# A change to a kernel

A Trainium2 kernel in raw Bass. Each change is traced through the code before it is run; then its result is given, and at the end why.

## The inputs

From the reference program:

~~~python
D_MODEL = 2048
BATCH = 1
SEQ = 512
DEPTH = 1
DEC_BATCH = 8
DEC_SEQ = 8
PAST_LEN = 2048
PAGE_SIZE = 128
MIX_WIDTH = D_MODEL
ATTN_WIDTH = MIX_WIDTH // 2
CONV_DIM = MIX_WIDTH - ATTN_WIDTH
HEAD_DIM = 64
N_HEADS = ATTN_WIDTH // HEAD_DIM
KV_HEADS = 4
Q_PER_KV = N_HEADS // KV_HEADS
KV_WIDTH = KV_HEADS * HEAD_DIM
N_BRANCH = 3
BLOCK = 64
N_SEL = 16
WINDOW = 512
CONV_W = 3
D_FF = 4 * D_MODEL
ALPHA = (2.0 * DEPTH) ** 0.25
BETA = (8.0 * DEPTH) ** -0.25
LN_EPS = 1e-5
Q_BLOCK = 32
NEG = -1e30
FORCED_SCORE = 1e9
PROJ_SPLITS = (ATTN_WIDTH, 2 * KV_WIDTH, 2 * KV_WIDTH, 2 * KV_WIDTH, N_HEADS * N_BRANCH, CONV_DIM, CONV_DIM, CONV_DIM)
PROJ_WIDTH = sum(PROJ_SPLITS)
kernel_name = 'nsa_shortconv_hymba_deepnorm_step'
_drawn_inputs = setup_inputs
def setup_inputs(seed: int = 0) -> dict:
    key = jax.random.key(seed)
    ks = jax.random.split(key, 20)
    nrm = jax.random.normal
    f32 = jnp.float32
    n_pages = PAST_LEN // PAGE_SIZE
    n_pool = (DEC_BATCH * n_pages * 5) // 4
    win_buf = min(WINDOW, PAST_LEN)
    page_table = jax.random.permutation(ks[6], n_pool)[:DEC_BATCH * n_pages].reshape(DEC_BATCH, n_pages).astype(jnp.int32)
    return {
        'x_prompt': nrm(ks[0], (BATCH, SEQ, D_MODEL), f32),
        'x_sample': nrm(ks[1], (DEC_BATCH, DEC_SEQ, D_MODEL), f32),
        'cache_cmp': nrm(ks[2], (DEPTH, n_pool, PAGE_SIZE, 2, KV_HEADS, HEAD_DIM), f32),
        'cache_slc': nrm(ks[3], (DEPTH, n_pool, PAGE_SIZE, 2, KV_HEADS, HEAD_DIM), f32),
        'cache_win': nrm(ks[4], (DEPTH, DEC_BATCH, win_buf, 2, KV_HEADS, HEAD_DIM), f32),
        'state_conv': nrm(ks[5], (DEPTH, DEC_BATCH, CONV_W - 1, CONV_DIM), f32),
        'page_table': page_table,
        'w_in': nrm(ks[7], (DEPTH, D_MODEL, PROJ_WIDTH), f32) * D_MODEL ** -0.5,
        'w_cmp_k': (1.0 + 0.1 * nrm(ks[8], (DEPTH, BLOCK, HEAD_DIM), f32)) / BLOCK,
        'w_cmp_v': (1.0 + 0.1 * nrm(ks[9], (DEPTH, BLOCK, HEAD_DIM), f32)) / BLOCK,
        'conv_w': nrm(ks[10], (DEPTH, CONV_W, CONV_DIM), f32) * CONV_W ** -0.5,
        'w_out': nrm(ks[11], (DEPTH, MIX_WIDTH, D_MODEL), f32) * (MIX_WIDTH ** -0.5 * BETA),
        'ln1_g': 1.0 + 0.02 * nrm(ks[12], (DEPTH, D_MODEL), f32),
        'ln1_b': 0.02 * nrm(ks[13], (DEPTH, D_MODEL), f32),
        'w_mlp1': nrm(ks[14], (DEPTH, D_MODEL, D_FF), f32) * D_MODEL ** -0.5,
        'w_mlp2': nrm(ks[15], (DEPTH, D_FF, D_MODEL), f32) * (D_FF ** -0.5 * BETA),
        'ln2_g': 1.0 + 0.02 * nrm(ks[16], (DEPTH, D_MODEL), f32),
        'ln2_b': 0.02 * nrm(ks[17], (DEPTH, D_MODEL), f32),
    }
def setup_inputs(seed=0):
    import zlib
    import numpy as np
    out = dict(_drawn_inputs(seed))
    spreads = {}
    factors = {'cache_cmp': 6.808,
     'cache_slc': 5.639,
     'w_cmp_k': 8.0,
     'w_cmp_v': 8.0,
     'ln1_g': 2.784,
     'ln1_b': 2.677,
     'ln2_g': 2.906,
     'ln2_b': 2.826}
    for name, (base, spread) in spreads.items():
        noise = np.random.default_rng([zlib.crc32(name.encode()), seed]).standard_normal(out[name].shape)
        drawn = base * np.exp(spread * noise) if base else spread * noise
        out[name] = jnp.asarray(drawn.astype(out[name].dtype))
    for name, factor in factors.items():
        out[name] = (out[name] * factor).astype(out[name].dtype)
    return out
~~~

## The kernel

This version passes the check below. Parts that the changes do not touch are left out, as marked.

~~~python
from contextlib import ExitStack
import numpy as np
import concourse.bass as bass
from concourse import mybir
ALU = mybir.AluOpType
ACT = mybir.ActivationFunctionType
AX = mybir.AxisListType
F32 = mybir.dt.float32
F32R = mybir.dt.float32r
I32 = mybir.dt.int32
U32 = mybir.dt.uint32
P = 128
D = 2048
TP = 512
NB, TS = 8, 8
# ... lines 16 to 21 stand in the diff
HD = 64
G, R = 4, 4
BLK = 64
NBLK = PAST // BLK
PBLK = TP // BLK
# ... lines 27 to 30 left out
EPS = 1e-5
# ... lines 32 to 34 left out
KT = D // P
PT_TOK = TP // P
# ... lines 37 to 40 left out
KV_CMP, KV_SLC, KV_WIN = 0, 4, 8
# ... lines 42 to 60 left out
XU = 4 * (PT_TOK + 1)
UNITS = PT_TOK * G * R
ROWW = 2 * G * HD
class Chain:
    def __init__(self, eng, sem):
        self.eng, self.sem, self.n, self.loop = eng, sem, 0, 0
    def __call__(self, ins):
        ins.then_inc(self.sem, 1)
        self.n += 1
        return self
    def wait(self):
        self.eng.wait_ge(self.sem, self.loop + self.n)
# ... lines 73 to 83 left out
def build(nc, x_prompt, x_sample, cache_cmp, cache_slc, cache_win, state_conv, page_table, w_in, w_cmp_k,
# ... lines 85 to 88 left out
    with ctx:
        def sem(name):
            return ctx.enter_context(nc.semaphore(name))
        base = -(-nc.sbuf_base // 64) * 64
        W0 = base
        A0 = W0 + 6 * 8192
        B0 = A0 + 2 * KT * T * 4
        C0 = B0 + (8 + NKV) * T * 4
        K0 = C0 + KT * T * 4
        fixed = [K0]
        def at(name, offset, shape, dt=F32):
            return nc.alloc_sbuf_tensor_at(name, shape, dt, offset=offset)
        def const(name, shape, dt=F32):
            t = at(name, fixed[0], shape, dt)
            fixed[0] += -(-int(np.prod(shape[1:])) * 4 // 32) * 32
            assert fixed[0] <= nc.sbuf_usable_end, (name, fixed[0], nc.sbuf_usable_end)
            return t
# ... lines 106 to 111 stand in the diff
        gath = [at(f"gath{i}", B0 + 16384 * i, [P, GROW, ROWW]) for i in range(2)]
        wcmp = at("wcmp", B0 + 32768, [P, 2, GROW, HD])
        part = [at(f"part{i}", B0 + 36864 + 2048 * i, [P, ROWW]) for i in range(2)]
        q_t = at("q_t", B0, [P, R, 2, T])
        kv_t = at("kv_t", B0 + 8 * T * 4, [P, NKV, T])
        x_t = at("x_t", C0, [P, KT, T])
        mix = at("mix", C0, [P, KT, T])
        xin = at("xin", C0, [P, T])
# ... lines 120 to 123 left out
        gates0 = at("gates0", C0 + 11264, [P, T])
        st_in = at("st_in", A0, [2 * NB, CONV])
# ... lines 126 to 130 left out
        same = at("same", W0 + 46592, [P, P])
# ... lines 132 to 134 left out
        before = at("before", W0 + 47232, [P, TS])
# ... lines 136 to 167 left out
        assert X0 + 65536 + 4096 <= B0
# ... lines 169 to 172 left out
        assert X0 + 65536 <= B0
        wb = [at(f"wb{i}", W0 + 8192 * (1 - i), [P, WIN // P, ROWW]) for i in range(2)]
        sS = [at("sS0", W0 + 16384, [P, NS_COLS]), at("sS1", B0, [P, NS_COLS])]
        vn = [at(f"vn{i}", B0 + 10304 + 2048 * i, [TS, 2, G * HD]) for i in range(2)]
        kT = [at(f"kT{i}", B0 + 14400 + 4096 * i, [P, 2, 512]) for i in range(2)]
        NPB = 22
        sT = at("sT", B0 + 22592, [P, NPB, P])
        sq_ = [at(f"qb{i}", B0 + 33856 + 1024 * i, [P, 2, P]) for i in range(2)]
        sst = [at(f"sst{i}", B0 + 35904 + 64 * i, [P, 3, 2]) for i in range(2)]
        o_sb = [at(f"o_sb{i}", B0 + 36224 + 512 * i, [P, P]) for i in range(2)]
        smx = [at(f"smx{i}", B0 + 36032 + 64 * i, [P, 8]) for i in range(2)]
        mix_hi = at("mix_hi", A0, [P, KT, T], F32R)
        mix_lo = at("mix_lo", A0 + KT * T * 4, [P, KT, T], F32R)
        h_hi = at("h_hi", A0, [P, KT, T], F32R)
        h_lo = at("h_lo", A0 + KT * T * 4, [P, KT, T], F32R)
        x_r = at("x_r", B0, [P, KT, T])
        h_t = at("h_t", C0, [P, KT, T])
# ... lines 190 to 204 stand in the diff
        pt_i = const("pt_i", [NPAGE // 2, 2 * NB], I32)
        pt_f = const("pt_f", [NPAGE // 2, 2 * NB])
        w_of = const("w_of", [NPAGE // 2, 1])
        spread = const("spread", [NPAGE // 2, P])
        p_of = const("p_of", [P, 1])
        idx = const("idx", [P, NGATH], U32)
        idx1 = [const(f"idx1{i}", [P, 1], U32) for i in range(4)]
        h_sum = const("h_sum", [P, T])
        w_rows = at("w_rows", A0 + 4096, [BLK, 4 * HD])
        wt = const("wt", [P, 2, BLK])
        LN1G, LN1B, LN2G, LN2B, CW = 0, KT, 2 * KT, 3 * KT, 4 * KT
        ps = ctx.enter_context(nc.psum_tensor("ps", [P, 8, 512], F32))
        def banks(a, n, cols):
            return ps[:, a:a + n, 0:cols]
        def flat(a, cols, rows=P):
            return ps[0:rows, a:a + 2, :].rearrange("p b c -> p (b c)")[:, 0:cols]
        x_dram = nc.dram_tensor("x_scratch", [P, KT * T], F32).ap()
# ... lines 222 to 225 left out
        s_par = sem("s_par")
        s_x = [sem(f"s_x{t}") for t in range(PT_TOK + 1)]
        s_asked, s_wcmp, s_pt, s_idx = sem("s_asked"), sem("s_wcmp"), sem("s_pt"), sem("s_idx")
        s_const = sem("s_const")
        s_w = [sem(f"s_w{i}") for i in range(2)]
        s_hi, s_lo, s_gemm, s_acc = sem("s_hi"), sem("s_lo"), sem("s_gemm"), sem("s_acc")
        s_tr = sem("s_tr")
        s_pre = sem("s_pre")
        s_xt, s_xhi, s_xlo, s_xsave = sem("s_xt"), sem("s_xhi"), sem("s_xlo"), sem("s_xsave")
        s_gath = [sem(f"s_gath{i}") for i in range(2)]
        s_idx1, s_gfree, s_part, s_sel, s_cmpv = sem("s_idx1"), sem("s_gfree"), sem("s_part"), sem("s_sel"), sem("s_cmpv")
        s_gate, s_xtd = sem("s_gate"), sem("s_xtd")
        s_wr = sem("s_wr")
        s_kvT, s_kvn, s_kvout = sem("s_kvT"), sem("s_kvn"), sem("s_kvout")
        s_one, s_b, s_a = sem("s_one"), sem("s_b"), sem("s_a")
        s_mask = sem("s_mask")
        s_q, s_qk, s_mx, s_ex, s_sc, s_pt_, s_pe, s_pv, s_of = (sem(n) for n in
            ("s_q", "s_qk", "s_mx", "s_ex", "s_sc", "s_ptr", "s_pe", "s_pv", "s_of"))
        s_sg = [sem(f"s_sg{i}") for i in range(4)]
        s_wb, s_vn = [sem(f"s_wb{i}") for i in range(2)], [sem(f"s_vn{i}") for i in range(2)]
        t_i, t_qb, t_kt, t_ke, t_qk, t_se, t_mx, t_ex, t_sc, t_pt, t_pe, t_pv, t_of = (sem(n) for n in
            ("t_i", "t_qb", "t_kt", "t_ke", "t_qk", "t_se", "t_mx", "t_ex", "t_sc", "t_pt", "t_pe", "t_pv", "t_of"))
        t_oc, t_ot = sem("t_oc"), sem("t_ot")
# ... lines 249 to 255 stand in the diff
        s_zlT, s_zlv, s_zout, s_out = sem("s_zlT"), sem("s_zlv"), sem("s_zout"), sem("s_out")
        block = ctx.enter_context(nc.Block())
        def times_cmp(v, m):
            rows = gath[v][:, :, m * G * HD:(m + 1) * G * HD].rearrange("p j (g d) -> p j g d", g=G)
            return nc.vector.tensor_tensor(rows, rows, wcmp[:, m, :, :].unsqueeze(2).broadcast_to([P, GROW, G, HD]), ALU.mult)
        def fold_rows(v, half, out):
            g = gath[v]
            return nc.vector.tensor_tensor(out, g[:, 0:half, :], g[:, half:2 * half, :], ALU.add)
        @block.sync
        def _(sp):
            for row, ap in ((LN1G, ln1_g), (LN1B, ln1_b), (LN2G, ln2_g), (LN2B, ln2_b)):
                sp.dma_start(pars[row:row + KT, :], ap.rearrange("o (k p) -> (o k) p", p=P)).then_inc(s_par, 16)
            sp.dma_start(pars[CW:CW + 3 * NCONV, :], conv_w.rearrange("o j (c p) -> (o j c) p", p=P)).then_inc(s_par, 16)
# ... lines 269 to 273 left out
            def load(s, halves, it=0):
                if s >= 2 or not isinstance(it, int):
                    sp.wait_ge(s_lo, s - 1 + it)
                for dst, src in halves:
                    sp.dma_start(dst, src).then_inc(s_w[s % 2], 16)
            def by_k(s, src):
                _, kt, n = src.shape
                dst = w_raw[s % 2][:, :].rearrange("p (k n) -> p k n", n=n)
                return [(dst[:, h:h + kt // 2, :], src[:, h:h + kt // 2, :]) for h in (0, kt // 2)]
            def q_halves(s, a, r):
                dst = w_raw[s % 2][:, :].rearrange("p (k gl n) -> p k gl n", gl=2, n=HD)
                return [(dst[:, :, gl, :], w_q_v[:, :, a, gl, r, :]) for gl in range(2)]
# ... lines 286 to 292 left out
            sp.wait_ge(s_tr, XU)
# ... lines 294 to 334 left out
            def load_window(h, i):
# ... lines 336 to 338 left out
                for m, rows in ((0, new_slc[:, :, 1, :]), (1, new_win[WIN - TS:WIN, :, 1, :])):
                    sp.dma_start(vn[h][:, m, :], rows[:, bass.ds(2 * i + h, 1), :].rearrange("t b x -> t (b x)")).then_inc(s_vn[h], 16)
# ... lines 341 to 345 left out
            def out_loads(s, i, u):
                n = bass.ds(i * (2 * P) + u * P, P)
                dst = w_raw[s % 2]
                loads = [(dst[gl * HD:(gl + 1) * HD, 0:CONV].rearrange("p (r a n) -> p r a n", r=R, a=2)[:, :, a, :],
                          w_att_v[a, gl][:, :, n]) for a in range(2) for gl in range(2)]
                return loads + [(dst[:, CONV:2 * CONV].rearrange("p (k n) -> p k n", n=P), w_cnv_v[:, :, n])]
# ... lines 352 to 370 left out
            for n in range(XU):
                q, t = n // (PT_TOK + 1), n % (PT_TOK + 1)
                cols = slice(q * 512, (q + 1) * 512)
                sp.wait_ge(o_cp[n % 2], n // 2 + 1)
                if t < PT_TOK:
                    sp.dma_start(y_prompt[0, t * P:(t + 1) * P, cols], o_rows[t][:, cols]).then_inc(s_out, 16)
                else:
                    sp.dma_start(y_sample.rearrange("b t d -> (b t) d")[:, cols], o_rows[t][0:TN, cols]).then_inc(s_out, 16)
            sp.wait_ge(s_out, 16 * (1 + XU))
            sp.wait_ge(s_zout, 32)
        @block.gpsimd
        def _(pool):
            pc = Chain(pool, s_pool)
# ... lines 384 to 389 stand in the diff
                                       base=0, pattern=[[-1, P]], channel_multiplier=1))
            pc(nc.gpsimd.affine_select(out=sel8[:, :], in_=sel8[:, :], compare_op=ALU.is_ge, fill=0.0,
                                       base=0, pattern=[[-GROW, P // GROW]], channel_multiplier=1))
            pc(nc.gpsimd.affine_select(out=spread[:, :], in_=spread[:, :], compare_op=ALU.is_ge, fill=0.0,
                                       base=0, pattern=[[1, P]], channel_multiplier=-16))
            pc.wait()
            pc(nc.gpsimd.affine_select(out=sel8[:, :], in_=sel8[:, :], compare_op=ALU.is_ge, fill=0.0,
                                       base=GROW - 1, pattern=[[GROW, P // GROW]], channel_multiplier=-1))
            pc(nc.gpsimd.affine_select(out=spread[:, :], in_=spread[:, :], compare_op=ALU.is_ge, fill=0.0,
                                       base=15, pattern=[[-1, P]], channel_multiplier=16))
            pc(nc.gpsimd.iota(p_of[:, :], pattern=[[0, 1]], base=0, channel_multiplier=1,
                              allow_small_or_imprecise_dtypes=True))
            pc(nc.gpsimd.iota(w_of[:, :], pattern=[[0, 1]], base=0, channel_multiplier=1,
# ... lines 403 to 408 stand in the diff
            def cmp_gather(i, v):
                slot = v % 2
                pool.wait_ge(s_gfree, 1 + v + 2 * i)
                nc.gpsimd.tensor_copy(idx1[slot][:, :], idx[:, bass.ds(2 * i + v, 1)]).then_inc(s_idx1, 1)
                pool.wait_ge(s_idx1, 1 + v + 2 * i)
                pool.sem_inc(s_asked, 1)
# ... lines 415 to 421 left out
            pc(nc.gpsimd.memset(tri[:, :, :], 1.0))
            pc(nc.gpsimd.memset(gexp[:, :, :], 0.0))
            pc(nc.gpsimd.memset(kbd[:, :, :], 0.0))
            pc(nc.gpsimd.memset(cbias[:, :, :], 0.0))
            pc.wait()
            pc(nc.gpsimd.affine_select(out=tri[:, :, :], in_=tri[:, :, :], compare_op=ALU.is_ge, fill=0.0,
                                       base=0, pattern=[[-TS, P // TS], [0, TS]], channel_multiplier=1))
            for br in range(3):
                pc(nc.gpsimd.affine_select(out=gexp[:, br, :].rearrange("c (h t) -> c h t", t=TS),
# ... lines 431 to 433 left out
            pc(nc.gpsimd.affine_select(out=cbias[:, :, :], in_=cbias[:, :, :], compare_op=ALU.is_ge, fill=NEG,
                                       base=1 - BLK, pattern=[[P, PT_TOK], [-BLK, PBLK]], channel_multiplier=1))
            pc.wait()
            pc(nc.gpsimd.affine_select(out=tri[:, :, :], in_=tri[:, :, :], compare_op=ALU.is_ge, fill=0.0,
                                       base=-1, pattern=[[TS, P // TS], [1, TS]], channel_multiplier=-1))
            pc.wait()
            pool.sem_inc(s_mask, 1)
            pool.wait_ge(s_gemm, 2 + S_OUT)
            pool.wait_ge(s_cmpv, 2 + NB)
            pc(nc.gpsimd.tensor_copy(cmp_t[:, :, :, :].rearrange("p b m n -> p (b m n)"),
                                     cmp_t0[:, :, :, :].rearrange("p b m n -> p (b m n)")))
            pc(nc.gpsimd.memset(wmask[:, :], 0.0))
            pc(nc.gpsimd.memset(causal[:, :], 0.0))
            pc.wait()
            pc(nc.gpsimd.affine_select(out=causal[:, :], in_=causal[:, :], compare_op=ALU.is_ge, fill=NEG,
                                       base=TP - P, pattern=[[-1, 2 * TP - P]], channel_multiplier=1))
            pc.wait()
            pool.sem_inc(s_mask, 1)
# ... lines 452 to 454 left out
            def seq_gather(h, i):
                for hh in range(2):
# ... lines 457 to 459 left out
                    pool.sem_inc(s_asked, 1)
# ... lines 461 to 478 left out
        def split_lo(dve, s, pairs=0):
            dve.wait_ge(s_hi, s + 1 + 2 * pairs)
            nc.vector.tensor_tensor(w_lo[s % 2][:, :], w_raw[s % 2][:, :], w_hi[s % 2][:, :].bitcast(F32),
                                    ALU.subtract).then_inc(s_lo, 1)
        def acc(s):
            return banks(2 * (s % 2), 2, TH)
        def y_copy(eng, n):
# ... lines 486 to 492 stand in the diff
                nc.vector.tensor_copy(dst, src).then_inc(o_cp[0], 1)
        @block.scalar
        def _(act):
            split_hi(act, S_GATE)
            def x_parts_act(t, n, q):
                act.wait_ge(s_tr, 4 * t + q + 1)
                src = ps[:, q, :].rearrange("p (k c) -> p k c", c=P)[:, :, 0:n]
                cols = bass.ds(t * P, n)
                if q < 3:
                    nc.scalar.activation(x_t[:, 4 * q:4 * q + 4, cols], src, ACT.Copy).then_inc(s_xt, 1)
                nc.scalar.activation(x_hi[:, 4 * q:4 * q + 4, cols], src, ACT.Copy).then_inc(s_xhi, 1)
# ... lines 504 to 520 left out
            nc.scalar.activation(sc[:, :, :], sc[:, :, :], ACT.Exp, scale=SCALE).then_inc(s_a, 1)
# ... lines 522 to 533 left out
            def p_exp(u, r):
                act.wait_ge(s_mx, u + 3 + 16 * r)
                st, n = pst[u % 4], (UNIT_TILE[u % 8] + 1) * P
                for br in range(2):
                    last = nc.scalar.activation(pS[u % 4][:, br, 0:n], pS[u % 4][:, br, 0:n], ACT.Exp,
                                                bias=st[:, 0, br:br + 1], scale=-1.0, accum_out=st[:, 1, br:br + 1])
                last.then_inc(s_ex, 1)
            def p_q(a, r):
                nc.scalar.activation(pq[a][:, :], q_t[:, bass.ds(r, 1), a, 0:TP].rearrange("p r t -> p (r t)"), ACT.Copy, scale=SCALE).then_inc(s_q, 1)
# ... lines 543 to 553 left out
            act.sem_inc(s_pe, 1)
# ... lines 555 to 562 left out
            def k_copy(h, i, c):
# ... lines 564 to 566 left out
                nc.scalar.activation(kT[kp][:, :, :], banks(2 * kp, 2, 512), ACT.Copy).then_inc(t_ke, 1)
            def s_exp(h, i):
                act.wait_ge(t_mx, h + 1 + 2 * i)
                for br, (c0, c1) in enumerate(((0, PAST + TS), (PAST + TS, NS_COLS))):
                    last = nc.scalar.activation(sS[h][:, c0:c1], sS[h][:, c0:c1], ACT.Exp,
                                                bias=sst[h][:, 0, br:br + 1], accum_out=sst[h][:, 1, br:br + 1])
# ... lines 573 to 598 left out
            act.sem_inc(t_ke, 2)
            act.sem_inc(t_pe, 2)
# ... lines 601 to 608 left out
            with act.Fori(0, KT // 2) as i:
                for v in range(2):
                    k = bass.ds(2 * i + v, 1)
                    nc.scalar.activation(mix_hi[:, k, :], mix[:, k, :], ACT.Copy).then_inc(s_mhi, 1)
            split_hi(act, S_OUT + 1)
# ... lines 614 to 638 stand in the diff
                nc.scalar.activation(rl[v][:, :].rearrange("p (h t) -> p h t", h=2), acc(s), ACT.Relu).then_inc(f_rl, 1)
                act.wait_ge(f_f, 2 + v + 1 + 8 * c + 2 * i)
                nc.scalar.activation(f_hi[:, bass.ds(2 * i + v, 1), :], fs[v][:, :], ACT.Copy).then_inc(f_h, 1)
            def chunk_act(c, last):
                with act.Fori(0, CT // 2) as i:
                    for u in range(2):
                        hidden_act(S_MLP + u, u, c, i)
                        split_hi(act, S_MLP + u + 2, 8 * c + i)
                with act.Fori(0, CT // 2 - last) as i:
                    for u in range(2):
                        split_hi(act, S_MLP + CT + u + 2, 8 * c + i)
# ... lines 650 to 658 stand in the diff
            dve.sem_inc(s_acc, 2)
            dve.sem_inc(s_gfree, 2)
            dve.sem_inc(s_cmpv, 2)
            dve.wait_ge(s_par, 7 * 16)
            dve.wait_ge(s_const, 1)
            dc(nc.vector.tensor_copy(pt_f[:, :], pt_i[:, :]))
            dc.wait()
            nc.vector.tensor_scalar(pt_f[:, :], pt_f[:, :], w_of[:, 0:1], None, ALU.subtract).then_inc(s_pt, 1)
            dve.wait_ge(s_pre, 1)
            nc.vector.tensor_scalar(idx[:, :], ps[:, 4, 0:NGATH], 16.0, p_of[:, 0:1], ALU.mult, ALU.add).then_inc(s_idx, 1)
            dve.wait_ge(s_pre, 2)
            dc(nc.vector.tensor_copy(pars_t[:, :], ps[:, 5, 0:88]))
# ... lines 671 to 673 left out
            def x_lo_part(t, n, q):
                src = ps[:, q, :].rearrange("p (k c) -> p k c", c=P)[:, :, 0:n]
                cols = bass.ds(t * P, n)
                dve.wait_ge(s_xhi, 4 * t + q + 1)
                if q == 3:
                    nc.vector.tensor_copy(x_t[:, 4 * q:4 * q + 4, cols], src).then_inc(s_xtd, 1)
                nc.vector.tensor_tensor(x_lo[:, 4 * q:4 * q + 4, cols], src,
                                        x_hi[:, 4 * q:4 * q + 4, cols].bitcast(F32), ALU.subtract).then_inc(s_xlo, 1)
# ... lines 682 to 687 left out
            def pieces(s):
                a = acc(s)
                return [(a[:, 0, :], 0), (a[:, 1, 0:TP - TH], TH), (a[:, 1, TP - TH:TH], TP)]
# ... lines 691 to 693 left out
            dve.wait_ge(s_xlo, XU)
# ... lines 695 to 698 left out
            dve.sem_inc(s_acc, 1)
# ... lines 700 to 703 left out
            def conv_xin(s, it):
# ... lines 705 to 707 left out
                dve.sem_inc(s_acc, 1)
            def conv_z(s, it, c):
                done(s, it)
                for src, t0 in pieces(s):
                    if t0 < TP:
                        dc(nc.vector.tensor_tensor(zpad[:, 2 + t0:2 + t0 + src.shape[1]], src, xin[:, t0:t0 + src.shape[1]], ALU.mult))
                    else:
                        dc(nc.vector.tensor_tensor(sample(zpad, 2, TS), src.rearrange("p (b t) -> p b t", b=NB),
                                                   xin[:, TP:T].rearrange("p (b t) -> p b t", b=NB), ALU.mult))
                dc(nc.vector.tensor_copy(sample(zpad, 0, 2), st_t[:, bass.ds(c, 1), :, :].rearrange("p c b j -> p (c b) j")))
                dc.wait()
                dve.sem_inc(s_acc, 1)
                dc(nc.vector.tensor_copy(zlast[:, bass.ds(c, 1), 0:2].rearrange("p c j -> p (c j)"), zpad[:, TP:TP + 2]))
                dc(nc.vector.tensor_copy(zlast[:, bass.ds(c, 1), 2:2 + 2 * NB].rearrange("p c (b j) -> p (c b) j", b=NB), sample(zpad, TS, 2)))
                taps = [pars_t[:, bass.ds(CW + j * NCONV + c, 1)] for j in range(3)]
                dc(nc.vector.tensor_scalar(fir[:, 0:ZW - 2], zpad[:, 2:ZW], taps[2], None, ALU.mult))
                for j in range(2):
                    dc.wait()
                    dc(nc.vector.scalar_tensor_tensor(fir[:, 0:ZW - 2], zpad[:, j:j + ZW - 2], taps[j], fir[:, 0:ZW - 2], ALU.mult, ALU.add))
            def conv_y(s, it, c):
# ... lines 728 to 730 left out
                for src, t0 in pieces(s):
                    if t0 < TP:
                        dc(nc.vector.tensor_tensor(out[:, t0:t0 + src.shape[1]], src, fir[:, t0:t0 + src.shape[1]], ALU.mult))
                    else:
                        dc(nc.vector.tensor_tensor(out[:, TP:T].rearrange("p (b t) -> p b t", b=NB),
                                                   src.rearrange("p (b t) -> p b t", b=NB), fir_sample(), ALU.mult))
                dc.wait()
                dve.sem_inc(s_acc, 1)
            def compress(i, v):
# ... lines 740 to 750 left out
                dve.sem_inc(s_gfree, 1)
# ... lines 752 to 773 left out
            def keep(dst, s, it):
                done(s, it)
                nc.vector.tensor_copy(dst.rearrange("p (h t) -> p h t", h=2), acc(s)).then_inc(s_acc, 1)
# ... lines 777 to 786 left out
            for m in range(2):
                keep_pair(m)
                dve.wait_ge(s_acc, 2 + S_KV + 2 * m + 2)
                rows = kv_t[:, KV_CMP + 2 * m:KV_CMP + 2 * m + 2, 0:TP].rearrange("p a (n l) -> p a n l", l=BLK)
# ... lines 791 to 822 left out
            dve.sem_inc(s_b, 1)
# ... lines 824 to 848 left out
            nc.vector.tensor_tensor(heads, heads, st1[:, :].unsqueeze(2).broadcast_to([P, PT_TOK * 16, PBLK]), ALU.subtract).then_inc(s_b, 1)
# ... lines 850 to 854 left out
            nc.vector.tensor_tensor(ss[:, :, :], seqs, st3[:, :].unsqueeze(2).broadcast_to([P, NB, NBLK]), ALU.subtract).then_inc(s_b, 1)
# ... lines 856 to 874 left out
            nc.vector.tensor_tensor(heads, heads, st1[:, :].unsqueeze(2).broadcast_to([P, PT_TOK * 16, PBLK]), ALU.mult).then_inc(s_b, 1)
# ... lines 876 to 880 left out
            nc.vector.tensor_tensor(ss[:, :, :], ss[:, :, :], st4[:, :].unsqueeze(2).broadcast_to([P, NB, NBLK]), ALU.mult).then_inc(s_b, 1)
            dve.wait_ge(s_b, 7)
            nc.vector.tensor_tensor(pg[:, :, :], ss[:, :, :], gs[:, 0, :].unsqueeze(2).broadcast_to([P, NB, NBLK]), ALU.mult).then_inc(s_b, 1)
# ... lines 884 to 888 left out
            dve.sem_inc(s_b, 1)
# ... lines 890 to 912 left out
            dve.sem_inc(s_b, 1)
# ... lines 914 to 932 left out
            def p_out(a, r):
                dve.wait_ge(s_pv, 8 * a + 7 + 3 + 16 * r)
                tile = mix[:, bass.ds(2 * r + a, 1), 0:TP].rearrange("p j t -> p (j t)")
                nc.vector.tensor_tensor(tile, tile, ps[:, 6 + a, :], ALU.add).then_inc(s_of, 1)
            dve.sem_inc(s_mx, 2)
            dve.sem_inc(s_of, 2)
# ... lines 939 to 950 left out
            def k_scores(h, i, c):
# ... lines 952 to 954 left out
                if c < 4:
                    hh = c // 2
                    bias = mb[:, bass.ds(2 * i + h, 1), hh * 16:(hh + 1) * 16].rearrange("p b n -> p (b n)")
                    ins = nc.vector.tensor_tensor(sS[h][:, c * 512:(c + 1) * 512].rearrange("p (j n s) -> p j n s", j=4, s=GROW),
                                                  ps[:, 4, :].rearrange("p (j n s) -> p j n s", j=4, s=GROW),
                                                  bias.unsqueeze(1).unsqueeze(3).broadcast_to([P, 4, 16, GROW]), ALU.add)
                elif c == 4:
                    ins = nc.vector.tensor_tensor(sS[h][:, PAST + TS:PAST + TS + WIN], ps[:, 4, :], wmask[:, :], ALU.add)
                else:
                    for m, at_ in enumerate((PAST, PAST + TS + WIN)):
                        ins = nc.vector.tensor_tensor(sS[h][:, at_:at_ + TS], ps[:, 4, m * TS:(m + 1) * TS], nmask[:, m, :], ALU.add)
# ... lines 966 to 976 left out
            def s_scale(h, i):
                st = sst[h]
                for br in range(2):
# ... lines 980 to 982 left out
                    dc(nc.vector.tensor_tensor(st[:, 2, br:br + 1], st[:, 2, br:br + 1], gs[:, 1 + br, bass.ds(2 * i + h, 1)], ALU.mult))
                    dc.wait()
                    for c0 in (0, 512, 1024, 1536) if br == 0 else (PAST + TS,):
                        nc.vector.tensor_scalar(sS[h][:, c0:c0 + 512], sS[h][:, c0:c0 + 512], st[:, 2, br:br + 1], None, ALU.mult).then_inc(t_sc, 1)
                for br, c0 in enumerate((PAST, PAST + TS + WIN)):
                    last = nc.vector.tensor_scalar(sS[h][:, c0:c0 + TS], sS[h][:, c0:c0 + TS], st[:, 2, br:br + 1], None, ALU.mult)
                last.then_inc(t_sc, 1)
            def s_out_add(h, i):
                dve.wait_ge(t_ot, h + 1 + 2 * i)
                for gl in range(2):
                    half = slice(gl * HD, (gl + 1) * HD)
                    tile = mix[half, 0:2 * R, bass.ds(16 * i + TP + TS * h, TS)].rearrange("p (r a) t -> p a r t", a=2)
                    last = nc.vector.tensor_tensor(
                        tile, tile, ps[half, 6, P:2 * P].rearrange("p (a g r t) -> p g a r t", a=2, g=2, r=R)[:, gl], ALU.add)
# ... lines 997 to 1013 left out
            dve.sem_inc(t_se, 1)
            dve.sem_inc(t_of, 1)
# ... lines 1016 to 1022 left out
            with dve.Fori(0, KT // 2) as i:
                for v in range(2):
                    k = bass.ds(2 * i + v, 1)
                    dve.wait_ge(s_mhi, v + 1 + 2 * i)
                    nc.vector.tensor_tensor(mix_lo[:, k, :], mix[:, k, :], mix_hi[:, k, :].bitcast(F32), ALU.subtract).then_inc(s_mlo, 1)
            split_lo(dve, S_OUT + 1)
            dve.wait_ge(s_xr, 16)
            def residual(s, i, u):
                done(s, 2 * i)
                k = bass.ds(2 * i + u, 1)
                nc.vector.scalar_tensor_tensor(h_t[:, k, :].rearrange("p k (h t) -> p (k h) t", h=2),
                                               x_r[:, k, :].rearrange("p k (h t) -> p (k h) t", h=2), ALPHA,
                                               acc(s), ALU.mult, ALU.add).then_inc(s_acc, 1)
            def clear_sum(turn):
                nc.vector.memset(h_sum[:, :], 0.0).then_inc(l_sum, 1)
            def add_up(s, it, turn, k):
                dve.wait_ge(s_acc, s + 3 + it)
                dve.wait_ge(l_sum, (KT + 1) * turn + 1 + k)
                nc.vector.tensor_tensor(h_sum[:, :], h_sum[:, :], h_t[:, bass.ds(k, 1), :].rearrange("p k t -> p (k t)"),
                                        ALU.add).then_inc(l_sum, 1)
            clear_sum(0)
            dve.wait_ge(s_mlo, KT)
            with dve.Fori(0, KT // 2) as i:
                for u in range(2):
# ... lines 1047 to 1082 stand in the diff
                dve.wait_ge(f_l, v + 1 + 8 * c + 2 * i)
                nc.vector.scalar_tensor_tensor(fs[v][:, :].rearrange("p (h t) -> p h t", h=2), acc(s), 0.0,
                                               rl[v][:, :].rearrange("p (h t) -> p h t", h=2), ALU.max, ALU.mult).then_inc(f_f, 1)
                dve.wait_ge(f_f, 2 + v + 1 + 8 * c + 2 * i)
                dve.sem_inc(s_acc, 1)
                dve.wait_ge(f_h, v + 1 + 8 * c + 2 * i)
                nc.vector.tensor_tensor(f_lo[:, bass.ds(2 * i + v, 1), :].rearrange("p k t -> p (k t)"), fs[v][:, :],
                                        f_hi[:, bass.ds(2 * i + v, 1), :].rearrange("p k t -> p (k t)").bitcast(F32), ALU.subtract).then_inc(f_l, 1)
            def add_out(c, i, u, first):
                s = S_MLP + CT + u
                done(s, 16 * c + 2 * i)
                for j in range(2):
                    view = h_t[:, bass.ds(4 * i + 2 * u + j, 1), :].rearrange("p k (h t) -> p (k h) t", h=2)
                    part_ = banks(2 * (s % 2) + 4 * j, 2, TH)
                    if first:
                        ins = nc.vector.scalar_tensor_tensor(view, view, ALPHA, part_, ALU.mult, ALU.add)
                    else:
                        ins = nc.vector.tensor_tensor(view, view, part_, ALU.add)
# ... lines 1101 to 1117 left out
                        add_out(c, CT // 2 - 1, u, first)
                        for j in range(2):
                            add_up(S_MLP + CT + u, 16 * c + CT - 2, 1, KT - 4 + 2 * u + j)
            dve.sem_inc(f_l, 2)
            chunk_dve(0, first=True)
# ... lines 1123 to 1131 stand in the diff
            pe.sem_inc(s_sel, 2)
            pe.wait_ge(s_const, 1)
            pe.wait_ge(s_pt, 1)
            pe.wait_ge(s_wr, 64)
            nc.tensor.matmul(ps[:, 4, 0:NGATH], spread[:, :], pt_f[:, :], start=True, stop=True).then_inc(s_pre, 1)
            nc.tensor.transpose(ps[:, 5, 0:88], pars[:, :], ident[0:88, 0:88])
            for c in range(NCONV):
                last = nc.tensor.transpose(ps[:, 6, c * 16:(c + 1) * 16], st_in[:, c * P:(c + 1) * P], ident[0:2 * NB, 0:2 * NB])
            for m in range(2):
                last = nc.tensor.transpose(ps[:, 7, m * BLK:(m + 1) * BLK], w_rows[:, m * P:(m + 1) * P], ident[0:BLK, 0:BLK])
            last.then_inc(s_pre, 1)
            for t in range(PT_TOK + 1):
                n = P if t < PT_TOK else TN
                pe.wait_ge(s_x[t], 16)
                for q in range(4):
                    if t:
                        pe.wait_ge(s_xlo, 4 * (t - 1) + q + 1)
                    for k in range(4):
                        last = nc.tensor.transpose(ps[:, q, k * P:k * P + n], x_rows[0:n, t, (4 * q + k) * P:(4 * q + k + 1) * P], ident[0:n, 0:n])
                    last.then_inc(s_tr, 1)
            def gemm(s, it, acts, kts=KT, tiles=1, n=P, ready=None, before=0):
# ... lines 1153 to 1156 left out
                for j in range(tiles):
                    out = banks(2 * (s % 2) + 4 * j, 2, TH)
                    for k in range(kts):
# ... lines 1160 to 1162 left out
                        for m, (w, x) in enumerate(((hi, a_hi), (hi, a_lo), (lo, a_hi))):
                            for h in range(2):
                                last = nc.tensor.matmul(out[:, h, :], w[:, at_:at_ + n], x[:, k, h * TH:(h + 1) * TH],
                                                        start=(k == 0 and m == 0), stop=(k == kts - 1 and m == 2))
                last.then_inc(s_gemm, 1)
            pe.wait_ge(s_xlo, XU)
# ... lines 1169 to 1188 left out
            for c in range(NCONV):
                last = nc.tensor.transpose(flat(4, CONV, 2 + 2 * NB)[:, c * P:(c + 1) * P], zlast[:, c, :], ident[:, :])
# ... lines 1191 to 1196 left out
            for t in range(PT_TOK + 1):
# ... lines 1198 to 1200 left out
                for m in range(NKV):
                    last = nc.tensor.transpose(ps[0:n, 3 * (t % 2) + m // 4, (m % 4) * P:(m % 4 + 1) * P],
                                               kv_t[:, m, t * P:t * P + n], ident[:, :])
                last.then_inc(s_kvT, 1)
            pe.wait_ge(s_gate, 2)
            for t in range(PT_TOK):
                last = nc.tensor.transpose(ps[:, 6, t * NG:(t + 1) * NG], gates0[0:NG, t * P:(t + 1) * P], ident[0:NG, 0:NG])
            last.then_inc(s_one, 1)
            pe.wait_ge(s_mask, 1)
            for m in range(3):
                last = nc.tensor.matmul(ps[:, 7, m * TN:(m + 1) * TN], gexp[:, m, :], gates0[0:NG, TP:T], start=True, stop=True)
# ... lines 1212 to 1214 left out
            for a in range(2):
                last = nc.tensor.transpose(ps[0:PBLK, 0, a * P:(a + 1) * P], kc[:, 2 + a, :], ident[:, :])
# ... lines 1217 to 1289 left out
            for first in (t_qk, t_pv, t_pt):
                pe.sem_inc(first, 12)
            pe.sem_inc(s_qk, 1)
            pe.sem_inc(s_pt_, 4)
            pe.sem_inc(s_pv, 2)
# ... lines 1295 to 1307 left out
            def k_turn(h, i, c):
# ... lines 1309 to 1314 left out
                for a in range(2):
                    for j in range(4):
                        src = sg[2 * h + c // 2][:, 4 * (c % 2) + j, a * P:(a + 1) * P] if c < 4 else wb[h][:, j, a * P:(a + 1) * P]
                        last = nc.tensor.transpose(ps[:, 2 * kp + a, j * P:(j + 1) * P], src, ident[:, :])
                last.then_inc(t_kt, 1)
            def k_qk(h, i, c):
# ... lines 1321 to 1325 left out
                for m in range(1 if c < 5 else 2):
                    for a in range(2):
                        rows = slice(a * HD, (a + 1) * HD)
                        if c < 5:
                            last = nc.tensor.matmul(ps[rows, 4, :], sq_[h][:, a, rows], kT[(h + c) % 2][:, a, :], start=True, stop=True)
# ... lines 1331 to 1334 left out
            def s_turn(h, i, g):
# ... lines 1336 to 1338 left out
                if g < 5:
                    for x in range(4):
                        c0 = (4 * g + x) * P + (TS if g == 4 else 0)
                        last = nc.tensor.transpose(ps[:, bank, x * P:(x + 1) * P], sS[h][:, c0:c0 + P], ident[:, :])
                else:
                    for m, c0 in enumerate((PAST, PAST + TS + WIN)):
                        last = nc.tensor.transpose(ps[0:TS, bank, m * P:(m + 1) * P], sS[h][:, c0:c0 + TS], ident[:, :])
                last.then_inc(t_pt, 1)
            def s_pvs(h, i, g):
# ... lines 1348 to 1352 left out
                for x in range(4 if g < 5 else 2):
                    for a in range(2):
                        cols = slice(G * HD + a * P, G * HD + (a + 1) * P)
# ... lines 1356 to 1364 left out
            def o_turn(h, i):
                pe.wait_ge(t_oc, h + 1 + 2 * i)
                nc.tensor.transpose(ps[:, 6, P:2 * P], o_sb[h][:, :], ident[:, :]).then_inc(t_ot, 1)
# ... lines 1368 to 1400 left out
            def norm_pe(turn, steps):
                pe.wait_ge(s_acc, 2 + steps)
                pe.wait_ge(l_sum, (KT + 1) * (turn + 1))
                for h in range(2):
                    last = nc.tensor.matmul(ps[:, 4 + h, 0:TH], means[:, :], h_sum[:, h * TH:(h + 1) * TH], start=True, stop=True)
# ... lines 1406 to 1415 stand in the diff
                    for u in range(2):
                        gemm(S_MLP + u, 0, (h_hi, h_lo), ready=l_lo)
                with pe.Fori(1 if first else 0, CT // 2) as i:
                    for u in range(2):
                        gemm(S_MLP + u, 16 * c + 2 * i, (h_hi, h_lo))
# ... lines 1421 to 1427 left out
            with pe.Fori(1, NCHUNK) as c:
                chunk_pe(c)
            norm_pe(1, END)
            for q in range(4):
# ... lines 1432 to 1441 stand in the diff
_OUTS = [(1, TP, D), (NB, TS, D), (1, 1, TP, 2, G, HD), (1, 1, TP, 2, G, HD), (1, 1, TP, 2, G, HD), (1, 1, 2, CONV),
         (1, NB, TS, 2, G, HD), (1, NB, TS, 2, G, HD), (1, NB, WIN, 2, G, HD), (1, NB, 2, CONV)]
def kernel(**inputs):
    import concourse.bacc as bacc
# ... lines 1446 to 1457 left out
~~~

## The check

Each version is built for the chip and then run in the instruction-level simulator with its race detector on. The run must end, and the outputs must be finite and agree with the reference within bounds. A version can fail by a data race, a semaphore race, a deadlock, NaN or inf, wrong values, a read of memory that it has not written, or a refusal by the build. The simulator fills memory that was never written with NaN and refuses most reads of bytes that still belong to an earlier tile. The race detector takes semaphore waits and drains, with what follows from them, as order. Queue order serves between TensorE's matmuls and transposes, except in the row-tile case below; on another engine it does not order a compute instruction's write after an earlier compute instruction's read, whatever the distance. It also counts as data races, when nothing orders them, two engines on one PSUM bank and 32-partition quadrant, reads included; two matmuls from different row tiles of one tiling mode into one bank and quadrant; and two Pool instructions in which different Q7 cores both read or both write the same 16 partitions, the cores being counted from each operand's start partition. A wait on an engine's compute instruction covers its earlier compute instructions. Most reads of SBUF or PSUM bytes last written under another tensor's name are refused, padding included.

## Change 1, to the kernel above

~~~diff
--- before.py
+++ after.py
@@ -16,6 +16,8 @@
 TN = NB * TS
 T = TP + TN
 TH = T // 2
+TQ = T // 4
+NSQ = 4
 PAGE, NPAGE = 128, 16
 PAST = PAGE * NPAGE
 WIN = 512
@@ -106,6 +108,7 @@
         w_raw = [at(f"w_raw{i}", W0 + 8192 * i, [P, 2048]) for i in range(2)]
         w_hi = [at(f"w_hi{i}", W0 + 8192 * (2 + i), [P, 2048], F32R) for i in range(2)]
         w_lo = [at(f"w_lo{i}", W0 + 8192 * (4 + i), [P, 2048], F32R) for i in range(2)]
+        pars = at("pars", A0 - 512, [88, P])
         x_hi = at("x_hi", A0, [P, KT, T], F32R)
         x_lo = at("x_lo", A0 + KT * T * 4, [P, KT, T], F32R)
         x_rows = at("x_rows", B0, [P, PT_TOK + 1, D])
@@ -190,15 +193,15 @@
         f_hi = at("f_hi", B0, [P, CT, T], F32R)
         f_lo = at("f_lo", B0 + CT * T * 4, [P, CT, T], F32R)
         Y0 = B0 + KT * T * 4
-        sqr = [at(f"sqr{i}", Y0 + 2304 * i, [P, T]) for i in range(2)]
-        rstd = at("rstd", Y0 + 4608, [P, T])
+        sqr = [at(f"sqr{i}", Y0 + 2304 * i, [P, T]) for i in range(NSQ)]
+        rstd = at("rstd", B0, [P, TQ])
         rl = [at(f"rl{i}", Y0 + 2304 * i, [P, T]) for i in range(2)]
         fs = [at(f"fs{i}", Y0 + 4608 + 2304 * i, [P, T]) for i in range(2)]
         o_rows = [at(f"o_rows{i}", A0 + 8192 * i, [P, D]) for i in range(PT_TOK + 1)]
         ident = const("ident", [P, P])
         means = const("means", [P, P])
         sel8 = const("sel8", [P, P // GROW])
-        pars = const("pars", [88, P])
+        pick = const("pick", [P, P])
         pars_t = const("pars_t", [P, 88])
         st_t = const("st_t", [P, NCONV, NB, 2])
         zlast = const("zlast", [P, NCONV, 2 + 2 * NB])
@@ -249,7 +252,7 @@
         s_mhi, s_mlo, s_xr = sem("s_mhi"), sem("s_mlo"), sem("s_xr")
         l_mean, l_sub, l_sq, l_acc, l_eps, l_sd, l_mul, l_aff, l_lo = (sem(n) for n in
             ("l_mean", "l_sub", "l_sq", "l_acc", "l_eps", "l_sd", "l_mul", "l_aff", "l_lo"))
-        l_sum = sem("l_sum")
+        l_sum, l_rep, s_pick = sem("l_sum"), sem("l_rep"), sem("s_pick")
         f_rl, f_f, f_h, f_l = sem("f_rl"), sem("f_f"), sem("f_h"), sem("f_l")
         o_tr, o_cp = sem("o_tr"), [sem(f"o_cp{i}") for i in range(2)]
         s_dve, s_pool = sem("s_dve"), sem("s_pool")
@@ -384,6 +387,7 @@
             pc(nc.gpsimd.memset(ident[:, :], 0.0))
             pc(nc.gpsimd.memset(means[:, :], 1.0 / D))
             pc(nc.gpsimd.memset(sel8[:, :], 1.0))
+            pc(nc.gpsimd.memset(pick[:, :], 0.0))
             pc(nc.gpsimd.memset(spread[:, :], 1.0))
             pc.wait()
             pc(nc.gpsimd.affine_select(out=ident[:, :], in_=ident[:, :], compare_op=ALU.not_equal, fill=1.0,
@@ -403,6 +407,10 @@
                               allow_small_or_imprecise_dtypes=True))
             pc.wait()
             pool.sem_inc(s_const, 1)
+            for q in range(4):
+                pc(nc.gpsimd.memset(pick[32 * q:32 * q + 1, :], 1.0))
+                pc.wait()
+            pool.sem_inc(s_pick, 1)
             pool.wait_ge(s_tr, XU)
             pool.wait_ge(s_idx, 1)
             pool.wait_ge(s_wcmp, 32)
@@ -486,7 +494,7 @@
             q, t = n // (PT_TOK + 1), n % (PT_TOK + 1)
             rows = P if t < PT_TOK else TN
             eng.wait_ge(o_tr, n + 1)
-            dst, src = o_rows[t][0:rows, q * 512:(q + 1) * 512], ps[0:rows, n % 8, :]
+            dst, src = o_rows[t][0:rows, q * 512:(q + 1) * 512], ps[0:rows, n % 4, :]
             if n % 2:
                 nc.scalar.activation(dst, src, ACT.Copy).then_inc(o_cp[1], 1)
             else:
@@ -614,25 +622,25 @@
             with act.Fori(0, KT // 2 - 1) as i:
                 for u in range(2):
                     split_hi(act, S_OUT + 2 + u, i)
+            nc.scalar.activation(pt_f[:, 0:1], w_of[:, 0:1], ACT.Sqrt)
             split_hi(act, S_MLP)
             split_hi(act, S_MLP + 1)
-            def norm_act(turn, b0, split):
-                with act.Fori(0, KT // 2) as i:
-                    for v in range(2):
-                        act.wait_ge(l_sub, KT * turn + v + 1 + 2 * i)
-                        act.wait_ge(l_acc, KT * turn + v + 1 + 2 * i)
-                        nc.scalar.activation(sqr[v][:, :], h_t[:, bass.ds(2 * i + v, 1), :].rearrange("p k t -> p (k t)"), ACT.Square).then_inc(l_sq, 1)
+            def norm_act(turn):
+                with act.Fori(0, KT // NSQ) as i:
+                    for v in range(NSQ):
+                        act.wait_ge(l_sub, KT * turn + v + 1 + NSQ * i)
+                        act.wait_ge(l_acc, KT * turn + v + 1 + NSQ * i)
+                        nc.scalar.activation(sqr[v][:, :], h_t[:, bass.ds(NSQ * i + v, 1), :].rearrange("p k t -> p (k t)"), ACT.Square).then_inc(l_sq, 1)
                 act.wait_ge(l_eps, 2 * turn + 1)
                 nc.scalar.activation(rstd[:, :], rstd[:, :], ACT.Sqrt).then_inc(l_sd, 1)
-                with act.Fori(0, KT // 2) as i:
-                    for v in range(2):
-                        k = bass.ds(2 * i + v, 1)
-                        act.wait_ge(l_mul, KT * turn + v + 1 + 2 * i)
-                        bias = pars_t[:, bass.ds(b0 + 2 * i + v, 1)]
-                        if split:
-                            nc.scalar.activation(h_hi[:, k, :], h_t[:, k, :], ACT.Identity, bias=bias)
-                        nc.scalar.activation(h_t[:, k, :], h_t[:, k, :], ACT.Identity, bias=bias).then_inc(l_aff, 1)
-            norm_act(0, LN1B, True)
+            norm_act(0)
+            with act.Fori(0, KT // 2) as i:
+                for v in range(2):
+                    k = bass.ds(2 * i + v, 1)
+                    act.wait_ge(l_mul, v + 1 + 2 * i)
+                    bias = pars_t[:, bass.ds(LN1B + 2 * i + v, 1)]
+                    nc.scalar.activation(h_hi[:, k, :], h_t[:, k, :], ACT.Identity, bias=bias)
+                    nc.scalar.activation(h_t[:, k, :], h_t[:, k, :], ACT.Identity, bias=bias).then_inc(l_aff, 1)
             def hidden_act(s, v, c, i):
                 act.wait_ge(s_gemm, s + 3 + 16 * c + 2 * i)
                 act.wait_ge(f_f, v + 1 + 8 * c + 2 * i)
@@ -650,9 +658,14 @@
             with act.Fori(0, NCHUNK - 1) as c:
                 chunk_act(c, 0)
             chunk_act(NCHUNK - 1, 1)
-            norm_act(1, LN2B, False)
-            for n in range(1, XU, 2):
-                y_copy(act, n)
+            norm_act(1)
+            for q in range(5):
+                for k in range(4 * q, 4 * q + 4) if q < 4 else ():
+                    act.wait_ge(l_mul, KT + k + 1)
+                    nc.scalar.activation(h_t[:, k, :], h_t[:, k, :], ACT.Identity, bias=pars_t[:, LN2B + k:LN2B + k + 1]).then_inc(l_aff, 1)
+                for n in range((PT_TOK + 1) * (q - 1), (PT_TOK + 1) * q) if q else ():
+                    if n % 2:
+                        y_copy(act, n)
         @block.vector
         def _(dve):
             dc = Chain(dve, s_dve)
@@ -1047,36 +1060,34 @@
                     residual(S_OUT + u, i, u)
                     add_up(S_OUT + u, 2 * i, 0, 2 * i + u)
                     split_lo(dve, S_OUT + u + 2, i)
-            def norm_dve(turn, g0, split):
+            def norm_dve(turn):
                 dve.wait_ge(l_mean, turn + 1)
                 with dve.Fori(0, KT // 2) as i:
                     for v in range(2):
                         k = bass.ds(2 * i + v, 1)
                         view = h_t[:, k, :].rearrange("p k (h t) -> p (k h) t", h=2)
                         nc.vector.tensor_tensor(view, view, banks(4, 2, TH), ALU.subtract).then_inc(l_sub, 1)
-                dve.wait_ge(l_acc, 2 + KT * (turn + 1))
-                nc.vector.tensor_scalar(rstd[:, :].rearrange("p (h t) -> p h t", h=2), banks(6, 2, TH), EPS, None, ALU.add).then_inc(l_eps, 1)
+                dve.wait_ge(l_acc, NSQ + KT * (turn + 1))
+                nc.vector.tensor_scalar(rstd[:, :], ps[:, 6, 0:TQ], EPS, None, ALU.add).then_inc(l_eps, 1)
                 dve.wait_ge(l_sd, turn + 1)
                 nc.vector.reciprocal(rstd[:, :], rstd[:, :]).then_inc(l_eps, 1)
-                dve.wait_ge(l_eps, 2 * turn + 2)
-                def scale(k):
-                    view = h_t[:, bass.ds(k, 1), :].rearrange("p k t -> p (k t)")
-                    nc.vector.scalar_tensor_tensor(view, view, pars_t[:, bass.ds(g0 + k, 1)], rstd[:, :], ALU.mult, ALU.mult).then_inc(l_mul, 1)
-                def low(k):
-                    dve.wait_ge(l_aff, k + 1)
-                    tile = bass.ds(k, 1)
-                    nc.vector.tensor_tensor(h_lo[:, tile, :], h_t[:, tile, :], h_hi[:, tile, :].bitcast(F32), ALU.subtract).then_inc(l_lo, 1)
-                scale(0)
-                scale(1)
-                with dve.Fori(0, KT // 2 - 1) as i:
-                    for v in range(2):
-                        scale(2 * i + v + 2)
-                        if split:
-                            low(2 * i + v)
-                if split:
-                    low(KT - 2)
-                    low(KT - 1)
-            norm_dve(0, LN1G, True)
+                dve.wait_ge(l_rep, turn + 1)
+            def scale(k, g0):
+                view = h_t[:, bass.ds(k, 1), :].rearrange("p k (q t) -> p (k q) t", q=4)
+                nc.vector.scalar_tensor_tensor(view, view, pars_t[:, bass.ds(g0 + k, 1)], banks(4, 4, TQ), ALU.mult, ALU.mult).then_inc(l_mul, 1)
+            def low(k):
+                dve.wait_ge(l_aff, k + 1)
+                tile = bass.ds(k, 1)
+                nc.vector.tensor_tensor(h_lo[:, tile, :], h_t[:, tile, :], h_hi[:, tile, :].bitcast(F32), ALU.subtract).then_inc(l_lo, 1)
+            norm_dve(0)
+            scale(0, LN1G)
+            scale(1, LN1G)
+            with dve.Fori(0, KT // 2 - 1) as i:
+                for v in range(2):
+                    scale(2 * i + v + 2, LN1G)
+                    low(2 * i + v)
+            low(KT - 2)
+            low(KT - 1)
             dve.sem_inc(f_f, 2)
             def hidden_dve(s, v, c, i):
                 dve.wait_ge(f_rl, v + 1 + 8 * c + 2 * i)
@@ -1123,9 +1134,13 @@
             with dve.Fori(1, NCHUNK - 1) as c:
                 chunk_dve(c)
             chunk_dve(NCHUNK - 1, last=True)
-            norm_dve(1, LN2G, False)
-            for n in range(0, XU, 2):
-                y_copy(dve, n)
+            norm_dve(1)
+            for q in range(6):
+                for k in range(4 * q, 4 * q + 4) if q < 4 else ():
+                    scale(k, LN2G)
+                for n in range((PT_TOK + 1) * (q - 2), (PT_TOK + 1) * (q - 1)) if q > 1 else ():
+                    if n % 2 == 0:
+                        y_copy(dve, n)
         @block.tensor
         def _(pe):
             pe.sem_inc(s_gemm, 2)
@@ -1406,10 +1421,17 @@
                 last.then_inc(l_mean, 1)
                 for k in range(KT):
                     pe.wait_ge(l_sq, KT * turn + k + 1)
-                    for h in range(2):
-                        last = nc.tensor.matmul(ps[:, 6 + h, 0:TH], means[:, :], sqr[k % 2][:, h * TH:(h + 1) * TH], start=(k == 0), stop=(k == KT - 1))
+                    for q in range(4):
+                        last = nc.tensor.matmul(ps[32 * q:32 * q + 32, 6, 0:TQ], means[:, 0:32], sqr[k % NSQ][:, q * TQ:(q + 1) * TQ],
+                                                start=(k == 0), stop=(k == KT - 1), tile_position=(0, 32 * q))
                     last.then_inc(l_acc, 1)
-            pe.sem_inc(l_acc, 2)
+                pe.wait_ge(s_pick, 1)
+                pe.wait_ge(l_eps, 2 * turn + 2)
+                for q in range(4):
+                    rows = slice(32 * q, 32 * q + 32)
+                    last = nc.tensor.matmul(ps[:, 4 + q, 0:TQ], pick[rows, :], rstd[rows, :], start=True, stop=True)
+                last.then_inc(l_rep, 1)
+            pe.sem_inc(l_acc, NSQ)
             norm_pe(0, S_MLP)
             def chunk_pe(c, first=False):
                 if first:
@@ -1432,10 +1454,10 @@
                 pe.wait_ge(l_aff, KT + 4 * q + 4)
                 for t in range(PT_TOK + 1):
                     n, rows = (PT_TOK + 1) * q + t, P if t < PT_TOK else TN
-                    if n >= 8:
-                        pe.wait_ge(o_cp[n % 2], (n - 8) // 2 + 1)
+                    if n >= 4:
+                        pe.wait_ge(o_cp[n % 2], (n - 4) // 2 + 1)
                     for k in range(4):
-                        last = nc.tensor.transpose(ps[0:rows, n % 8, k * P:(k + 1) * P], h_t[:, 4 * q + k, t * P:t * P + rows], ident[:, :])
+                        last = nc.tensor.transpose(ps[0:rows, n % 4, k * P:(k + 1) * P], h_t[:, 4 * q + k, t * P:t * P + rows], ident[:, :])
                     last.then_inc(o_tr, 1)
 _INS = ["x_prompt", "x_sample", "cache_cmp", "cache_slc", "cache_win", "state_conv", "page_table", "w_in",
         "w_cmp_k", "w_cmp_v", "conv_w", "w_out", "ln1_g", "ln1_b", "w_mlp1", "w_mlp2", "ln2_g", "ln2_b"]
~~~

### Trace

1. Hunks in order.
- `TQ = T // 4` = 144, `NSQ = 4`.
- `pars` moves from a constant to `A0 - 512`.
- `sqr` grows to four tiles, and `rstd` becomes `[P, TQ]` at `B0`.
- Constant `pick` `[P, P]` takes the place of `pars`.
- Semaphores `l_rep` and `s_pick` are new.
- Pool clears `pick`, then writes ones in rows 0, 32, 64, 96.
- `y_copy` reads bank `n % 4`.
- ACT gets an early Sqrt into `pt_f`, four-deep squares, and a split tail.
- DVE: `norm_dve` ends at `l_rep`, `scale` reads banks 4-7, and the tail is interleaved.
- PE: variance goes into bank 6 by column tiles, replication matmuls fill banks 4-7, the seed is `NSQ`, and output transposes use banks 0-3.

2. `pars` occupies W0+48640 to W0+49152, the end of `w_lo[1]`. Does anything reach it before `transpose(ps[:, 5, 0:88], pars...)`? `st_in` starts at A0; `same` ends at W0+47104 and `before` at W0+47264. The writer of `w_lo[1]` is DVE. Its stream has `dve.wait_ge(s_pre, 2)`, raised by a PE transpose issued after the one reading `pars`. The printed DVE lines before that wait hold no `split_lo`. Rows are 4*16 + 3*8 = 88, all loaded, with `s_par` at 7*16 ahead of the transpose through `s_pt`. Later `split_lo` writes cover the whole `w_lo` tile, so the old name does not persist.

3. Constants: the old `pars` took 512 bytes per partition and `pick` takes 512. The total is unchanged.

4. `pick`: the zero memset is followed by `pc.wait()`. Each one-row memset is followed by another wait. Different Q7 cores do touch partitions 32-47 (core 2 in the full memset, the first core from start partition 32), but the waits order them. PE reads after `pe.wait_ge(s_pick, 1)`, raised once after the last wait.

5. Sizes: `Y0` = B0+36864, and four squares of 2304 end at B0+46080. C0 is B0+(8+NKV)*2304; the printed KV bases 0, 4, 8 suggest NKV = 12, giving exactly 46080. The old `fs[1]` ended at the same byte, so the extent has not grown.

6. Does `rstd` at B0 damage `x_r` in turn 0? `residual` reads `x_r` and raises `s_acc`; PE waits `2 + steps`, then raises `l_mean` and `l_acc`; DVE waits `l_acc` before writing. In turn 1 `f_hi` is read by PE gemms before `norm_pe(1, END)`, so the `l_acc` wait covers those reads. After turn 0 ACT writes `f_hi[0]` only after a gemm's `s_gemm`, a PE instruction later than the replication reads. No overlap is left open.

7. Do `sqr[2]` and `sqr[3]` collide with `fs`? Before turn 1, DVE's last reads of `fs` precede its `l_sub` increments, for which ACT waits. After turn 0, `fs` is written only after `f_rl`, which follows `s_gemm` and hence PE's reads of the squares.

8. Square ring: the seed is 4. For i=0, v=0..3 the waits on `l_acc` are 1..4 and pass. For i=1, v=0 the wait is 5, which is k=0's matmuls done, and that reuses `sqr[0]`. For i=3, v=3 the wait is 16, so k=11 is done, the previous user of slot 3. DVE waits 4+16 = 20. Turn 1: first wait 17 against 20, last DVE wait 36. PE reads `k % NSQ`, matching. The four-deep ring is counted correctly.

9. Variance: each matmul has K=128, M=32, output partitions 32q..32q+31 of bank 6, N=144, `tile_position=(0, 32 * q)`. Could one `start=(k == 0)` wipe another group? The Trainium skill's PSUM page makes the cleared region the bank times the quadrants written, and these are disjoint. They are column tiles of one row tile, so no row-tile clash. All 128 partitions of columns 0..143 are written before DVE reads them. DVE's subtraction reads banks 4 and 5 only.

10. Each quadrant q of `rstd` holds quarter q of the tokens, repeated on 32 rows. Sqrt waits `2 * turn + 1`; reciprocal raises `l_eps` to `2 * turn + 2`; PE waits for it. `pick[rows]` has its single one in row 32q, so K=32 gives one copy of the quarter on 128 partitions. The result is not multiplied by 32.

11. The replication uses row tiles 0, 32, 64, 96. Do they share a bank? Outputs are banks 4, 5, 6, 7, one each. DVE's reads of 4 and 5 (`l_sub`) and of 6 precede `l_eps` on DVE, so the PE wait covers them. Operand starts match at 0/32/64/96, and the Trainium skill's TensorE page allows those row positions. No `tile_position` is passed here, though, and q=3 starts at partition 96; whether the builder derives that position is not shown by any printed line. Existing lines rely on derived starts 0 and 64 only.

12. `scale`: `[P, 4, 144]` in SBUF, one PSUM input `banks(4, 4, TQ)`, and a per-partition scalar. That is one PSUM tensor input, legal. The removed `l_eps` wait is implied by `l_rep`. In turn 0 the first gemms write banks 0-3; use of `4 * j` comes after the first pair, which has `ready=l_lo`, and the last `low` follows every `scale` on DVE. Whether `ready` waits for every k is in left-out lines. The `s_gemm` and `f_h` chain through DVE's later hidden work also follows all scales.

13. The early Sqrt reads `w_of` rows 0-7 (values 0..7) and writes `pt_f`. PE's `pt_f` read precedes `s_tr`, for which ACT has waited, and `s_const` precedes that. Finite and ordered.

14. The output tail, as a deadlock question. DVE scales groups 0, 1, 2, then copies 0, 2, 4. ACT finishes group 1, then copies 1, 3. PE n=4 waits `o_cp[0]` >= 1; DVE copy 0 needs only `o_tr` 1. ACT's group 2 needs scales 8-11, issued before DVE's first copy. Middle: PE n=10 waits `o_cp[0]` >= 4, copy 6, made by DVE at q=3 after scale 15; copy 6 needs only transpose 6. PE n=14 waits copy 10 at DVE q=4. Last: PE n=19 waits `o_cp[1]` >= 8, copy 15, made by ACT at q=4 before 17 and 19. All turns can proceed, and both copy sequences rise in order, as SP's `n // 2 + 1` needs.

15. Bank reuse in the tail: n and n-4 have the same parity, and `(n - 4) // 2 + 1` is exactly copy n-4. Scales still read banks 4-7 while transposes use 0-3, so no collision. Banks 0-3 were last read before `s_acc` 2+END.

16. Weighing: no order, count, address or value fault was found. The riskiest new access is the replication into banks 4-7 from `rstd`, closed by `pe.wait_ge(l_eps, 2 * turn + 2)` and `dve.wait_ge(l_rep, turn + 1)`. The residual doubt is a build refusal at the undeclared row position 96. The forecast is a pass.

Verdict before the run: it passes the check (chance of passing: 70 in 100).

### Result

The version passed the check. It also gave the right result on a Trainium2 chip.

## Why change 1 passed

A near version failed with a data race:

~~~text
RaceCondition: Serialization hazard (Pool instruction with Q7 core 2 writing SBUF partitions 32-47 then Pool instruction with Q7 core 0 writing SBUF partitions 32-47): the earlier instruction is Pool instruction #14 and engine Pool is only synchronized with Pool instructions through #13 when the current instruction issues; two Q7 cores both reading, or both writing, the same 16 SBUF partitions at the same time can corrupt data and hang the Pool engine (seen on trn2 hardware). Make the Pool engine wait for the earlier instruction's completion before it issues the current one.
Earlier instruction:
[cut]
~~~

From that version to this one:

~~~diff
--- before.py
+++ after.py
@@ -253,5 +253,5 @@
         l_mean, l_sub, l_sq, l_acc, l_eps, l_sd, l_mul, l_aff, l_lo = (sem(n) for n in
             ("l_mean", "l_sub", "l_sq", "l_acc", "l_eps", "l_sd", "l_mul", "l_aff", "l_lo"))
-        l_sum, l_rep = sem("l_sum"), sem("l_rep")
+        l_sum, l_rep, s_pick = sem("l_sum"), sem("l_rep"), sem("s_pick")
         f_rl, f_f, f_h, f_l = sem("f_rl"), sem("f_f"), sem("f_h"), sem("f_l")
         o_tr, o_cp = sem("o_tr"), [sem(f"o_cp{i}") for i in range(2)]
@@ -402,6 +402,4 @@
             pc(nc.gpsimd.affine_select(out=spread[:, :], in_=spread[:, :], compare_op=ALU.is_ge, fill=0.0,
                                        base=15, pattern=[[-1, P]], channel_multiplier=16))
-            for q in range(4):
-                pc(nc.gpsimd.memset(pick[32 * q:32 * q + 1, :], 1.0))
             pc(nc.gpsimd.iota(p_of[:, :], pattern=[[0, 1]], base=0, channel_multiplier=1,
                               allow_small_or_imprecise_dtypes=True))
@@ -410,4 +408,8 @@
             pc.wait()
             pool.sem_inc(s_const, 1)
+            for q in range(4):
+                pc(nc.gpsimd.memset(pick[32 * q:32 * q + 1, :], 1.0))
+                pc.wait()
+            pool.sem_inc(s_pick, 1)
             pool.wait_ge(s_tr, XU)
             pool.wait_ge(s_idx, 1)
@@ -1424,4 +1426,5 @@
                                                 start=(k == 0), stop=(k == KT - 1), tile_position=(0, 32 * q))
                     last.then_inc(l_acc, 1)
+                pe.wait_ge(s_pick, 1)
                 pe.wait_ge(l_eps, 2 * turn + 2)
                 for q in range(4):
~~~

The easiest place to break was the row writes into `pick`. The message states the rule: two Q7 cores may not both write the same 16 partitions unless Pool waits for the earlier instruction. By the check's rules the cores count from the operand's start partition.

In the near version the `pick` loop followed the second `affine_select` on `sel8` and the one on `spread`, with no wait between. `sel8` spans 128 partitions from 0, so core 2 writes 32-47. `memset(pick[32 * q:32 * q + 1, :], 1.0)` at q = 1 starts at 32, so core 0 writes there. The message names no tensors; the `sel8` select is the likely earlier one, since `spread` has 8 rows.

Now the loop stands after the `pc.wait()` that precedes `pool.sem_inc(s_const, 1)`. That wait covers the selects and both iotas, and the `pc.wait()` after each row write covers whatever Pool issues next. Since `s_const` is now raised before the ones are written, `pool.sem_inc(s_pick, 1)` and `pe.wait_ge(s_pick, 1)` order PE's read of `pick`. Dropping only that pair was not run.

The trace in hindsight. Step 4 decided it: it found core 2 and the first core on partitions 32-47 and closed the pair with the waits. It set the row writes against the full `pick` memset only; the likely pair in the near version was with the `sel8` select, which the wait before `s_const` covers. The result settles step 11's doubt: matmuls on rows from partition 96 without `tile_position` build and give right values. Step 12 left the gemms' `ready` waits to left-out lines, and step 5 inferred NKV = 12 (20 * 2304 = 46080).

To carry over. When a Pool instruction is added whose operand starts at a partition other than 0, list the Pool instructions before and after it that read (where it reads) or write (where it writes) the same 16 partitions from another start, and find the completion wait or drain between each pair.
